# A change to a kernel

A Trainium2 kernel in Tile for eight cores. Each change is traced through the code before it is run; then its result is given, and at the end why.

## The inputs

From the reference program:

~~~python
D_MODEL = 1024
BATCH = 1
SEQ = 512
DEPTH = 2
GRID_W = 64
CTX_LEN = 256
EPS = 1e-6
N_MOD = 6
POOL_GROUPS = 4
POOL_GDIM = D_MODEL // 16
POOL_DIM = POOL_GROUPS * POOL_GDIM
POOL_WINDOWS = (2, 4, 8, 16)
SSD_HEADS = 4
SSD_HEAD_DIM = 64
SSD_INNER = SSD_HEADS * SSD_HEAD_DIM
SSD_GROUPS = 2
SSD_STATE = 64
SSD_CONV = 5
SSD_CHUNK = 128
SSD_DIRS = 2
SSD_XBC = SSD_INNER + 2 * SSD_GROUPS * SSD_STATE
SSD_PROJ = SSD_INNER + SSD_XBC + SSD_DIRS * SSD_HEADS
ATTN_HEADS = 4
ATTN_KV_HEADS = 2
HEAD_DIM = 128
ATTN_REP = ATTN_HEADS // ATTN_KV_HEADS
ATTN_DIM = ATTN_HEADS * HEAD_DIM
KV_DIM = ATTN_KV_HEADS * HEAD_DIM
ATTN_PROJ = ATTN_DIM + 2 * KV_DIM
Q_BLOCK = 128
ROPE_THETA = 10000.0
D_MIX = POOL_DIM + SSD_INNER + ATTN_DIM
D_IN = POOL_DIM + SSD_PROJ + ATTN_PROJ
D_FF = -(-(8 * D_MODEL) // (3 * 256)) * 256
kernel_name = 'hybrid_pool_ssd_gqa_dit_block'
_drawn_inputs = setup_float32
def setup_float32(seed: int = 0) -> dict:
    key = jax.random.key(0)
    ks = jax.random.split(key, 24)
    f32 = jnp.float32
    def nrm(k, shape, scale):
        return jax.random.normal(k, shape, f32) * scale
    dt0 = jnp.exp(jax.random.uniform(ks[13], (DEPTH, SSD_DIRS, SSD_HEADS), f32, math.log(1e-3), math.log(1e-1)))
    return {
        'x': nrm(ks[0], (BATCH, SEQ, D_MODEL), 1.0),
        'c': nrm(ks[1], (BATCH, D_MODEL), 1.0),
        'ctx': nrm(ks[2], (BATCH, CTX_LEN, D_MODEL), 1.0),
        'c_ctx': nrm(ks[3], (D_MODEL,), 1.0),
        'norm1_w': 1.0 + nrm(ks[4], (DEPTH, D_MODEL), 0.05),
        'norm2_w': 1.0 + nrm(ks[5], (DEPTH, D_MODEL), 0.05),
        'w_mod': nrm(ks[6], (DEPTH, D_MODEL, N_MOD * D_MODEL), 0.5 * D_MODEL ** -0.5),
        'b_mod': nrm(ks[7], (DEPTH, N_MOD * D_MODEL), 0.02),
        'w_in': nrm(ks[8], (DEPTH, D_MODEL, D_IN), D_MODEL ** -0.5),
        'pool_w': nrm(ks[9], (DEPTH, POOL_GROUPS, POOL_GDIM, POOL_GDIM), POOL_GDIM ** -0.5),
        'pool_scale': 1.0 + nrm(ks[10], (DEPTH, POOL_DIM), 0.1),
        'conv_w': nrm(ks[11], (DEPTH, SSD_CONV, SSD_XBC), SSD_CONV ** -0.5),
        'conv_b': nrm(ks[12], (DEPTH, SSD_XBC), 0.02),
        'dt_bias': dt0 + jnp.log(-jnp.expm1(-dt0)),
        'a_log': jnp.log(jax.random.uniform(ks[14], (DEPTH, SSD_DIRS, SSD_HEADS), f32, 1.0, 16.0)),
        'd_skip': 1.0 + nrm(ks[15], (DEPTH, SSD_DIRS, SSD_HEADS), 0.1),
        'ssd_norm_w': 1.0 + nrm(ks[16], (DEPTH, SSD_INNER), 0.05),
        'q_norm_w': 1.0 + nrm(ks[17], (DEPTH, HEAD_DIM), 0.05),
        'k_norm_w': 1.0 + nrm(ks[18], (DEPTH, HEAD_DIM), 0.05),
        'w_out': nrm(ks[19], (DEPTH, D_MIX, D_MODEL), D_MIX ** -0.5),
        'w1': nrm(ks[20], (DEPTH, D_MODEL, D_FF), D_MODEL ** -0.5),
        'w3': nrm(ks[21], (DEPTH, D_MODEL, D_FF), D_MODEL ** -0.5),
        'w2': nrm(ks[22], (DEPTH, D_FF, D_MODEL), D_FF ** -0.5),
    }
def setup_float32(seed=0):
    import zlib
    import numpy as np
    out = dict(_drawn_inputs(seed))
    spreads = {}
    factors = {'ctx': 4.852,
     'norm1_w': 3.055,
     'pool_scale': 2.761,
     'conv_b': 8.0,
     'd_skip': 8.0,
     'ssd_norm_w': 5.096,
     'q_norm_w': 8.0,
     'k_norm_w': 8.0}
    for name, (base, spread) in spreads.items():
        noise = np.random.default_rng([zlib.crc32(name.encode()), seed]).standard_normal(out[name].shape)
        drawn = base * np.exp(spread * noise) if base else spread * noise
        out[name] = jnp.asarray(drawn.astype(out[name].dtype))
    for name, factor in factors.items():
        out[name] = (out[name] * factor).astype(out[name].dtype)
    return out
def setup_inputs():
    return {k: jnp.asarray(v).astype(jnp.bfloat16) for k, v in setup_float32(0).items()}
~~~

## The kernel

This version passes the check below. Parts that the changes do not touch are left out, as marked.

~~~python
import numpy as np
import ml_dtypes
import concourse.bass as bass
from concourse import mybir
BF = mybir.dt.bfloat16
F32 = mybir.dt.float32
AF = mybir.ActivationFunctionType
OP = mybir.AluOpType
AX = mybir.AxisListType
GRP = [list(range(8))]
EPS = 1e-6
NEG = -1.0e30
# ... lines 13 to 94 left out
def kernel(tc, ins, outs):
    nc = tc.nc
    pe, dve, act, gp, sp = nc.tensor, nc.vector, nc.scalar, nc.gpsimd, nc.sync
# ... lines 98 to 103 left out
    with contextlib.ExitStack() as es:
        cpool = es.enter_context(tc.sbuf_pool(name="const", bufs=1))
        wp = es.enter_context(tc.sbuf_pool(name="weights", bufs=1))
        ap_ = es.enter_context(tc.sbuf_pool(name="acts", bufs=1))
        tp = es.enter_context(tc.sbuf_pool(name="tmp", bufs=2))
        ps = es.enter_context(tc.psum_pool(name="psum", bufs=4))
        def psS(shape, dt=F32, tag="s", bufs=4):
            return ps.tile(shape, dt, name=tag, tag=tag, bufs=bufs)
        def psB(shape, dt=F32):
            return ps.tile(shape, dt, name="b", tag="b", bufs=2)
# ... lines 114 to 134 left out
        ident = cpool.tile([128, 128], BF, name="ident")
        ones = cpool.tile([128, 128], BF, name="ones")
# ... lines 137 to 158 left out
        def wpieces(l, nm):
            dct, c0, c1 = {"wxb": (wxb, 512, 1032), "wkv": (wkv, 1544, 2056), "wq": (wq, 1032, 1544), "wpz": (wpz, 0, 512)}[nm]
# ... lines 161 to 171 left out
        for (c0, n, off) in ((0, 64, bass.ds(hs_r * 64, 64)), (64, 64, bass.ds(g_r * 64 + 256, 64)), (128, 128, slice(384, 512))):
# ... lines 173 to 260 left out
        AS = {}
        def mod_as(l, which):
            sc = mod[l][:, (1 + 3 * which) * 8:(2 + 3 * which) * 8]
            A = cpool.tile([128, 8, 2], F32, name=f"A{l}{which}")
# ... lines 265 to 271 left out
        xsT = ap_.tile([128, 8, 96], F32, name="xsT")
# ... lines 273 to 276 left out
        for q in range(2):
# ... lines 278 to 280 left out
            qs = slice(4 * q, 4 * q + 4)
# ... lines 282 to 288 left out
        wrm = cpool.tile([128, 512], BF, name="wrm")
# ... lines 290 to 294 left out
        def stats(src, n, nsplit=1, sq=None):
            if sq is None:
                sq = tp.tile([128, 8, 96], BF, name="sq")
                m = 8 // nsplit
                for q in range(nsplit):
                    act.activation(sq[:, q * m:(q + 1) * m, 0:n], src[:, q * m:(q + 1) * m], AF.Square)
            pss = psS([128, 96])
            for k in range(8):
                pe.matmul(pss[:, 0:n], onesd[:], sq[:, k, 0:n], start=(k == 0), stop=(k == 7))
            rs = tp.tile([128, 96], F32, name="rs")
            rstd(rs[:, 0:n], pss[:, 0:n], 1.0, "rsl")
            return rs
        br1 = lambda a, ci, n: a[:, :, ci].unsqueeze(2).to_broadcast([128, 8, n])
        def adaln_half(src, H, T1, h, A, S, dst, lo, pre, rs):
# ... lines 309 to 315 left out
            for ci, a0, a1 in regs:
                o = dst[:, :, a0:a1] if lo is None else t1[:, :, a0:a1]
                dve.tensor_tensor(o, t1[:, :, a0:a1], br1(S, ci, a1 - a0), OP.add)
            if lo is not None:
                act.copy(dst, t1)
                gp.tensor_tensor(lo, t1, dst, OP.subtract)
        def pre_k(src, T, T1, h, kk, A):
            ks = slice(4 * kk, 4 * kk + 4)
            H = T // 2
            for ci, a0, a1 in [(0, 0, 32)] + ([(1, 32, 48)] if H == 48 else []):
                if h is None:
                    v = lambda a: a[:, ks, 0:T].rearrange("p k (h t) -> p k h t", h=2)[:, :, :, a0:a1]
                    dve.tensor_tensor(v(T1), v(src), A[:, ks, ci].unsqueeze(2).unsqueeze(3).to_broadcast([128, 4, 2, a1 - a0]), OP.mult)
                else:
                    v = lambda a: a[:, ks, h * H + a0:h * H + a1]
                    dve.tensor_tensor(v(T1), v(src), A[:, ks, ci].unsqueeze(2).to_broadcast([128, 4, a1 - a0]), OP.mult)
        def fin_k(T1, H, h, kk, rs, S, dst):
            ks = slice(4 * kk, 4 * kk + 4)
            t1 = T1[:, ks, h * H:(h + 1) * H]
            dve.tensor_tensor(t1, t1, rs.unsqueeze(1).to_broadcast([128, 4, H]), OP.mult)
            for ci, a0, a1 in [(0, 0, 32)] + ([(1, 32, 48)] if H == 48 else []):
                dve.tensor_tensor(dst[:, ks, a0:a1], t1[:, :, a0:a1], S[:, ks, ci].unsqueeze(2).to_broadcast([128, 4, a1 - a0]), OP.add)
# ... lines 338 to 340 left out
        def layer_consts(l):
            c2 = cpool.tile([96, 2, 128], F32, name="c2", tag="c2")
            s2 = cpool.tile([96, 2, 128], F32, name="s2", tag="s2")
            cos = tf[0:96, TF_COS:TF_COS + 128]
            sin = tf[0:96, TF_SIN:TF_SIN + 128].rearrange("p (a f t) -> p a f t", a=2, f=2)
            for j in range(2):
                w = qkw[:, j, l]
                gp.tensor_tensor(c2[:, j], cos, w, OP.mult)
                for hf in range(2):
                    w_ = w.rearrange("p (a f t) -> p a f t", a=2, f=2)[:, :, 1 - hf]
                    gp.tensor_tensor(s2[:, j].rearrange("p (a f t) -> p a f t", a=2, f=2)[:, :, hf], sin[:, :, hf], w_, OP.mult)
            C6[l], S6[l] = c2, s2
        def conv_consts(l):
            pcw = psS([128, 16], BF)
            pe.transpose(pcw[:, 0:6], cwst[0:6, l, 0:128], ident[0:6, 0:6])
            pe.transpose(pcw[:, 8:14], cwst[0:6, l, 128:256], ident[0:6, 0:6])
            cwc = cpool.tile([128, 16], F32, name=f"cwc{l}")
            cwb = cpool.tile([128, 2], BF, name=f"cwb{l}")
            cbs = cpool.tile([128, 2], F32, name=f"cbs{l}")
# ... lines 360 to 363 left out
            def pe_part():
                pcb = psS([128, 1])
                pe.matmul(pcb[:], tb[:, TB_SELC:TB_SELC + 128], cwb[:, 0:1], start=True, stop=True)
                return pcb
            def dve_part(pcb):
                cwm = cpool.tile([128, 2, 5, 128], BF, name="cwm", tag="cwm")
                for k in range(5):
                    (gp if l else dve).tensor_scalar(cwm[:, 0, k], ident[:], cwc[:, k:k + 1], None, OP.mult)
                for k in range(5):
                    (gp if l else dve).tensor_scalar(cwm[:, 1, k], tb[:, TB_SELC:TB_SELC + 128], cwc[:, 8 + k:9 + k], None, OP.mult)
                cw[l], cbias[l] = cwm, cbs
                hm = tp.tile([128, 3, 8], F32, name="hm")
                dve.tensor_tensor(hm[:], hv[:, :, l * 8:(l + 1) * 8],
                                  tf[:, TF_OHB:TF_OHB + 8].unsqueeze(1).to_broadcast([128, 3, 8]), OP.mult)
                h3 = cpool.tile([128, 3], F32, name=f"h3{l}")
# ... lines 379 to 381 left out
            def act_part():
                ea = cpool.tile([128, 1], F32, name=f"ea{l}")
                act.activation(ea[:], hsel[l][:, 1:2], AF.Exp)
                ncA[l] = ea
            return pe_part, dve_part, act_part
        def fold_consts(l):
            pp = psS([128, 4], BF)
            pe.transpose(pp[:], psc[0:4, l], ident[0:4, 0:4])
            sc_ = cpool.tile([128, 4], F32, name=f"scol{l}")
            dve.tensor_copy(sc_[:], pp[:])
            psl = cpool.tile([64, 4], F32, name=f"psl{l}")
            dve.tensor_copy(psl[:], pp[0:64, :])
            scol[l] = sc_
            pscl[l] = psl
        xpad = ap_.tile([128, 2, 776], BF, name="xpad")
# ... lines 397 to 403 stand in the diff
        ysrc = ap_.tile([64, 8, 96], BF, name="ysrc")
        gp.memset(ysrc[:], 0.0)
        def table(name):
            act.preload_act_table_set(name)
        pidv = nc.vector.partition_id()
        dirv = pidv % 2
        FW, BW = (4, 5, 0, 1, 2, 3), (5, 4, 3, 2, 1, 0)
# ... lines 411 to 415 left out
        rs0 = stats(xsT[:], 96, sq=sq0)
        warm(8)
        load_wo(0)
        hi = ap_.tile([128, 8, 96], BF, name="hi")
        lo = ap_.tile([128, 8, 96], BF, name="lo")
        T1 = new_t1()
        mod_red(0, 0, 16)
        mod_as(0, 0)
        hv48 = lambda a, h: a[:, :, 48 * h:48 * h + 48]
        for l in range(2):
            last = l == 1
            A, S = AS[l, 0]
            if l == 0:
                for h in range(2):
                    adaln_half(hv48(xsT, h), 48, T1, h, A, S, None, None, True, None)
# ... lines 431 to 441 stand in the diff
                for j in range(4):
                    o = (pxx[:, 0], pxx[:, 1], pbc[:, 0], pcd[:, 0:96])[j]
                    for k in range(8):
# ... lines 445 to 461 stand in the diff
            xBr = ap_.tile([128, 8, 96], BF, name="xBr")
            Cr = ap_.tile([128, 8, 96], BF, name="Cr")
            dtr = ap_.tile([96, 8, 8], F32, name="dtr")
            with tc.collective(replica_groups=GRP, shared_outs=[xBr[:], Cr[:], dtr[:]], sems=3) as cc:
                s0, s1, s2 = cc.sems
                cc.remote_dma_broadcast_einops(xBr[:], xBs[:], remote_sem=s0, rearrange="R p S f -> S p R f")
                cc.remote_dma_broadcast_einops(Cr[:], Cs[:], remote_sem=s1, repeat="R p f -> S p R f")
                cc.remote_dma_broadcast_einops(dtr[:], dts[:], remote_sem=s2, repeat="R p f -> S p R f")
# ... lines 470 to 472 left out
            hls = (hi, lo) if HL[l] else (hi,)
            nh = len(hls)
            def proj(o, p, w, c0, c1, ks=range(8)):
                for k in ks:
                    pe.matmul(o, p[:, k], w[:, k, c0:c1], start=(k == 0 and p is hi), stop=(k == 7 and p is hls[-1]))
            sm = lambda nm, dt=F32, n=6: tp.tile([128, n], dt, name=nm, bufs=1)
            pq = psS([96, 512])
            proj(pq[:], hi, wq[l], 0, 512)
# ... lines 481 to 485 left out
            pk = psS([96, 256])
            for p in hls:
                proj(pk[:], p, wkv[l], 0, 256)
            for j, src in enumerate((xBr, Cr)):
                v = src[:].rearrange("p r (h t) -> p (r h) t", h=2)
                gp.tensor_copy(xpad[:, j, 2:514].rearrange("p (a t) -> p a t", t=32), v[:, :, 0:32])
                gp.tensor_copy(xpad[:, j, 518:774].rearrange("p (a t) -> p a t", t=16), v[:, :, 32:48])
# ... lines 493 to 500 left out
            def rope(eng, h0, n, src):
                j = 1 if h0 else 0
                r1 = tp.tile([96, n, 128], F32, name=f"r1{j}", tag=f"r{j}")
                r2 = tp.tile([96, n, 128], F32, name=f"r2{j}", tag=f"r{j}")
                eng.tensor_tensor(r1[:], src, C6[l][:, j].unsqueeze(1).to_broadcast([96, n, 128]), OP.mult)
                s5 = S6[l][:, j].rearrange("p (a f t) -> p a f t", a=2, f=2)
                for hf in range(2):
                    eng.tensor_tensor(v5(r2[:])[:, :, :, hf], v5(src)[:, :, :, 1 - hf],
                                      s5[:, :, hf].unsqueeze(1).to_broadcast([96, n, 2, 32]), OP.mult)
                yield
                eng.tensor_tensor(r1[:], r1[:], r2[:], OP.add)
                yield
                rkb = rk[:, h0:h0 + n].unsqueeze(2).to_broadcast([96, n, 128])
                if HL[l]:
                    eng.tensor_tensor(r2[:], r1[:], rkb, OP.mult)
# ... lines 516 to 518 left out
                else:
                    eng.tensor_tensor(qkh[:, h0:h0 + n], r1[:], rkb, OP.mult)
                    yield
                yield
            hold[0] = act.copy(qcp[:], pq[:].rearrange("p (h c) -> p h c", c=128))
# ... lines 524 to 528 left out
            for h in range(4):
                act.activation(sqk[:, h], qcp[:, h], AF.Square, accum_out=ssk[:, h:h + 1])
            rstd(rk[:, 0:4], ssk[:, 0:4], 1.0 / 128.0, "rql")
            act.copy(kcp[:], pk[:].rearrange("p (h c) -> p h c", c=128))
            rq = rope(dve, 0, 4, qcp[:])
            next(rq)
            pv_ = psS([96, 256])
            for k in range(8):
                pe.matmul(pv_[:], hi[:, k], wkv[l][:, k, 256:512], start=(k == 0), stop=(k == 7))
            dto = tp.tile([96, 8, 8], F32, name="dto", bufs=1)
            dtt = tp.tile([96, 8], F32, name="dtt", bufs=1)
            dve.tensor_tensor(dto[:], dtr[:], tf[0:96, TF_OHB:TF_OHB + 8].unsqueeze(1).to_broadcast([96, 8, 8]), OP.mult)
            dve.tensor_reduce(dtt[:], dto[:], axis=AX.X, op=OP.add)
            pdt = psS([128, 6])
# ... lines 543 to 551 left out
            dve.scalar_tensor_tensor(ab[:], vdt[:], -1.0, vdt[:], OP.mult, OP.max)
            act.activation(ex[:], ab[:], AF.Exp, scale=-1.0)
            act.activation(ln[:], ex[:], AF.Ln, bias=1.0)
            for h in range(2):
                act.activation(sqk[:, h], kcp[:, h], AF.Square, accum_out=ssk[:, 4 + h:5 + h])
            rstd(rk[:, 4:6], ssk[:, 4:6], 1.0 / 128.0, "rkl")
            for _ in rope(gp, 4, 2, kcp[:]):
# ... lines 559 to 561 left out
            dve.tensor_scalar(a_[:], dt_[:], ncA[l][:, 0:1], -1.0, OP.mult, OP.mult)
            def conv(j):
                pc = psB([128, 1024])
                for c0, o, n in ((0, 0, 512), (512, 516, 256)):
                    for k in range(5):
                        pe.matmul(pc[:, c0:c0 + n], cw[l][:, j, k], xpad[:, j, o + k:o + k + n], start=(k == 0), stop=(k == 4))
                return pc
            pcX = conv(0)
            pcs = psS([128, 2, 6])
            pe.matmul(pcs[:, 0], tf[:, TF_TRI:TF_TRI + 128], a_[:], start=True, stop=True)
            pe.matmul(pcs[:, 1], onesf[:], a_[:], start=True, stop=True)
            tms = ap_.tile([96, 8, 160], BF, name="tms")
            zr = tp.tile([96, 256], F32, name="zr", bufs=1)
            act.copy(tms[:, :, 0:128].rearrange("p (v r) c -> p v r c", v=2),
                     pv_[:].rearrange("p (v c) -> p v c", v=2).unsqueeze(2).to_broadcast([96, 2, 4, 128]))
# ... lines 577 to 582 left out
            dve.tensor_tensor(c18[:, :, 2], res[:], c18[:, :, 1], OP.subtract)
            dve.tensor_tensor(dd[:], pcs[:, 1], csl[:], OP.subtract)
            act.activation(Dd[:], dd[:], AF.Exp)
            act.activation(et[:], pcs[:, 1], AF.Exp)
            next(rq)
            ppz = psS([96, 512])
            for k in range(8):
                pe.matmul(ppz[:], hi[:, k], wpz[l][:, k, 0:512], start=(k == 0), stop=(k == 7))
# ... lines 591 to 598 stand in the diff
            atk = [ap_.tile([128, 8, 96], BF, name=f"atk{j}") for j in range(nh)]
            for j, src in enumerate((qkh, qkl)[0:nh]):
                pTq = psS([128, 4, 96], BF)
                for h in range(4):
                    pe.transpose(pTq[:, h], src[:, h], ident[0:96, 0:96])
                dve.tensor_copy(atq[:, :, 48 * j:48 * j + 48], pTq[:].rearrange("p h (f t) -> p (h f) t", f=2))
            for j, src in enumerate((qkh, qkl)[0:nh]):
                pTk = psS([128, 2, 96], BF)
                for h in range(2):
                    pe.transpose(pTk[:, h], src[:, 4 + h], ident[0:96, 0:96])
                (act.copy if j == 0 else dve.tensor_copy)(
                    atk[j][:].rearrange("p (v r) t -> p v r t", v=2), pTk[:].unsqueeze(2).to_broadcast([128, 2, 4, 96]))
            table("silu_and_others")
            XB = ap_.tile([128, 768], BF, name="XB")
            Cc = ap_.tile([128, 768], BF, name="Cc")
            zs = ap_.tile([96, 256], F32, name="zs")
            pcC = conv(1)
            act.activation(XB[:], pcX[:, 0:768], AF.Silu, bias=cbias[l][:, 0:1])
            act.activation(Cc[:], pcC[:, 0:768], AF.Silu, bias=cbias[l][:, 1:2])
            act.activation(zs[:], zr[:], AF.Silu)
# ... lines 619 to 623 left out
            aqr = ap_.tile([128, 8, 48 * nh], BF, name="aqr", tag="hr00")
            akr = [ap_.tile([128, 8, 96], BF, name=f"akr{j}") for j in range(nh)]
            tmr = ap_.tile([96, 8, 160], BF, name="tmr", tag="hr10")
            with tc.collective(replica_groups=GRP, shared_outs=[aqr[:], tmr[:]] + [a[:] for a in akr], sems=2 + nh) as cc:
                jobs = [(tmr, tms), (aqr, atq), (akr[0], atk[0])] + ([(akr[1], atk[1])] if nh == 2 else [])
                for sem, (o, i_) in zip(cc.sems, jobs):
                    cc.remote_dma_broadcast_einops(o[:], i_[:], remote_sem=sem, rearrange="R p S f -> S p R f")
                for sem, (o, i_) in zip(cc.sems, jobs):
                    cc.wait_inc(sem, 16, acquire=[o[:]])
            pX = psS([128, 6, 128], BF)
            for i in range(6):
                pe.transpose(pX[:, i], XB[:, i * 128:(i + 1) * 128], ident[:])
            Xp = tp.tile([128, 6, 64], BF, name="Xp", bufs=1)
            Xd = tp.tile([128, 6, 64], BF, name="Xd", bufs=1)
            Bt = tp.tile([128, 6, 64], BF, name="Bt", bufs=1)
            dve.tensor_copy(Bt[:], pX[:, :, 64:128])
            dve.tensor_tensor(Xp[:], pX[:, :, 0:64], dt_[:].unsqueeze(2).to_broadcast([128, 6, 64]), OP.mult)
            dve.tensor_tensor(Xd[:], Xp[:], Dd[:].unsqueeze(2).to_broadcast([128, 6, 64]), OP.mult)
            p3f = p3[:].rearrange("k j t -> k (j t)")
# ... lines 643 to 668 stand in the diff
            qc = ap_.tile([128, 2, 384], BF, name="qc")
            for j in range(nh):
                hold[0] = dve.tensor_copy(qc[:, j, 0:256].rearrange("p (r t) -> p r t", t=32), aqr[:, :, 48 * j:48 * j + 32])
                dve.tensor_copy(qc[:, j, 256:384].rearrange("p (r t) -> p r t", t=16), aqr[:, :, 48 * j + 32:48 * j + 48])
            if l == 0:
                load_wmod(0, 2048, 6144)
                load_w13(l, 0)
# ... lines 676 to 679 left out
            def scores(qt):
                if qt < 2:
                    qv = lambda j: qc[:, j, qt * 128:(qt + 1) * 128]
                    kv = lambda j, c: akr[j][:, 4 * c:4 * c + 4]
                    pA = psB([128, 2, 512])
                    chunks = [(c, pA[:, c, 0:384]) for c in range(2)]
                    pv = pA[:, :, 0:384]
                    Pd = P_all[:, qt].rearrange("p (c r) t -> p c (r t)", c=2)
                else:
                    qv = lambda j: qc[:, j, 256:384]
                    kv = lambda j, c: akr[j][:].rearrange("p r (h t) -> p r h t", h=2)[:, :, :, 32:48]
                    pA = psS([128, 256])
                    chunks = [(0, pA[:])]
                    pv = pA[:].rearrange("p (a t) -> p a t", t=16)
                    Pd = P_all[:, 2].rearrange("p r (h t) -> p (r h) t", h=2)[:, :, 32:48]
                for c, o in chunks:
                    pe.matmul(o, qv(0), kv(0, c), start=True, stop=(nh == 1))
                    if nh == 2:
                        pe.matmul(o, qv(0), kv(1, c), start=False, stop=False)
                        pe.matmul(o, qv(1), kv(0, c), start=False, stop=True)
                sco[qt] = (pv, Pd)
            mxs, rss, dgs = {}, {}, {}
            def smax(qt):
                mx = tp.tile([128, 1], F32, name=f"mx{qt}", bufs=1)
                dve.tensor_reduce(mx[:], sco[qt][0], axis=AX.XY, op=OP.max)
                nm = tp.tile([128, 1], F32, name=f"nm{qt}", bufs=1)
                i = dve.tensor_scalar(nm[:], mx[:], -sc, None, OP.mult)
                mxs[qt] = nm
                return i
            def sexp(qt):
                pv, Pd = sco[qt]
                rss[qt] = tp.tile([128, 1], F32, name=f"rs{qt}", bufs=1)
                act.activation(Pd, pv, AF.Exp, scale=sc, bias=mxs[qt][:, 0:1], accum_out=rss[qt][:])
            def sdiag(qt):
                rr = tp.tile([128, 1], F32, name=f"rr{qt}", bufs=1)
                dve.reciprocal(rr[:], rss[qt][:])
                dg = tp.tile([128, 128], BF, name=f"dg{qt}", bufs=1)
                dve.tensor_scalar(dg[:], ident[:], rr[:, 0:1], None, OP.mult)
                dgs[qt] = dg
            def transp(qt, engs):
                for q4 in range(2):
                    pTt = psS([96, 4, 128])
                    for r in range(4):
# ... lines 723 to 731 stand in the diff
                                         Pst[64:128, bass.ds(b0, 1)].rearrange("p o c -> p (o c)"),
                                         et[64:128, bass.ds(b0, 1)],
                                         pst[64:128, bass.ds(b0, 1)].rearrange("p o c -> p (o c)"), OP.mult, OP.add)
            smax(0)
            sexp(0)
            scores(1)
            Pb = tp.tile([128, 6, 64], BF, name="Pb", bufs=1)
            dve.tensor_copy(Pb[64:128], Pst[64:128])
            M = tp.tile([128, 768], BF, name="M", tag="sq")
            dve.tensor_tensor(M[:, 0:512], pSs[0][:], E[:, 0:512], OP.mult)
            smax(1)
            sexp(1)
            dve.tensor_tensor(M[:, 512:768], pSs[1][:], E[:, 512:768], OP.mult)
            sdiag(0)
            pys = [psS([64, 512]), psS([64, 256])]
            for i in range(4 if last else 6):
# ... lines 748 to 758 stand in the diff
            u = tmr[:, :, 128:160]
            pe.matmul(pP[:], pm(0), u, start=True, stop=False)
            pe.matmul(pP[:, 1:8], pm(1), u[:, 0:7], start=False, stop=False)
            pe.matmul(pP[:, 0:7], pm(2), u[:, 1:8], start=False, stop=False)
            pe.matmul(pP[:, 0:1], pm(3), u[:, 0:1], start=False, stop=False)
            pe.matmul(pP[:, 7:8], pm(4), u[:, 7:8], start=False, stop=True)
            pls = ap_.tile([96, 8, 32], BF, name="pls")
            act.copy(pls[:], pP[:])
            if not last:
                scores(2)
            yv = ysrc[:].rearrange("p r (h t) -> p (r h) t", h=2)
            dve.scalar_tensor_tensor(yv[:, :, 0:32], XB[0:64, 0:512].rearrange("p (a t) -> p a t", t=32),
                                     hsel[l][0:64, 2:3], pys[0][:].rearrange("p (a t) -> p a t", t=32), OP.mult, OP.add)
            if not last:
                dve.scalar_tensor_tensor(yv[:, :, 32:48], XB[0:64, 512:768].rearrange("p (a t) -> p a t", t=16),
                                         hsel[l][0:64, 2:3], pys[1][:].rearrange("p (a t) -> p a t", t=16),
                                         OP.mult, OP.add)
            ysr = ap_.tile([64, 8, 96], BF, name="ysr")
            plr = ap_.tile([96, 8, 32], BF, name="plr")
            if l == 0:
                mod_mm(0, 16, 48, "0b")
                mb = cpool.tile([128, 8, 64], F32, name="modr", tag="modr")
            with tc.collective(replica_groups=GRP, shared_outs=[ysr[:], plr[:]] + ([mb[:]] if l == 0 else []), sems=3 - l) as cc:
                s1, s2 = cc.sems[0:2]
                cc.remote_dma_broadcast_einops(plr[:], pls[:], remote_sem=s2, rearrange="R p S f -> S p R f")
                cc.remote_dma_broadcast_einops(ysr[:], ysrc[:], remote_sem=s1, rearrange="R p S f -> S p R f")
                if l == 0:
                    cc.remote_dma_broadcast_einops(mb[:], modp[0, 16][:].rearrange("p a b -> p (a b)"), remote_sem=cc.sems[2],
                                                   repeat="R p f -> S p R f")
                    modp[0, 16] = mb
                cc.wait_inc(s1, 16, acquire=[ysr[:]])
# ... lines 790 to 796 stand in the diff
            sdiag(1)
            if l == 0:
                load_wmod(1, 0, 6144)
                hold[0] = None
            pv(0)
            transp(1, "ad")
            if not last:
                sdiag(2)
                pv(1)
                transp(2, "ad")
            pg = psS([96, 4, 64])
# ... lines 808 to 818 stand in the diff
                act.activation(gq[:, 128 * g:128 * g + 128], gt[:, 128 * g:128 * g + 128], AF.Square,
                               accum_out=gs[:, g:g + 1])
            pooled = ap_.tile([64, 4, 96], BF, name="pooled")
            act.copy(pooled[:], pp_[:])
            if l == 0:
                mod_red(0, 16, 48)
                mod_as(0, 1)
            gr = tp.tile([96, 2], F32, name="gr", bufs=1)
            rstd(gr[:], gs[:], 1.0 / 128.0, "grl")
            stg = ap_.tile([96, 4, 64], BF, name="stg")
# ... lines 829 to 840 stand in the diff
                                               rearrange="R p S f -> S p R f")
                cc.wait_inc(cc.sems[0], 16, acquire=[aor[:]])
            T = 64 if last else 96
            ppw = psS([64, 4, 96])
            for j in range(4):
                pe.matmul(ppw[:, j], pwst[:, l, j], pooled[:, j], start=True, stop=True)
            pmx = psS([128, 4, 96], BF)
            for j in range(4):
                pe.transpose(pmx[64:128, j], stg[:, j], ident[0:96, 0:96])
            mx8 = ap_.tile([128, 4, 96], BF, name="mx8")
            for p0, src, scl in ((0, ppw[:], pscl[l][:]), (64, pmx[64:128], scol[l][64:128])):
                if last:
                    dve.tensor_tensor(mx8[p0:p0 + 64, :, 0:64].rearrange("p j (h t) -> p j h t", h=2),
                                      src.rearrange("p j (h t) -> p j h t", h=2)[:, :, :, 0:32],
                                      scl.unsqueeze(2).unsqueeze(3).to_broadcast([64, 4, 2, 32]), OP.mult)
                else:
                    dve.tensor_tensor(mx8[p0:p0 + 64], src, scl.unsqueeze(2).to_broadcast([64, 4, 96]), OP.mult)
            pmo = [psS([128, 2, T]) for _ in range(4)]
            pof = lambda d: pmo[d // 2][:, d % 2]
            g1 = mod[l][:, 16:24]
            if last:
                xs1 = ap_.tile([128, 8, 64], F32, name="xs1")
                cur = xs1
            else:
                cur = xsT
            A2, S2 = AS[l, 1]
            T1 = new_t1()
            h2 = ap_.tile([128, 2, 8, 48], BF, name="h2")
# ... lines 869 to 872 left out
            for d in range(8):
# ... lines 874 to 876 left out
                if d % 2:
# ... lines 878 to 880 left out
                    for ci, a0, a1 in ((0, 0, 32), (1, 32, 48))[0:1 if last else 2]:
                        dve.tensor_tensor(v(tg[:, :, 0:T], a0, a1), v(pmo[q][:], a0, a1),
                                          g1[:, 2 * q:2 * q + 2, ci].unsqueeze(2).unsqueeze(3).to_broadcast([128, 2, 2, a1 - a0]), OP.mult)
                    xo_ = xsT[:, 2 * q:2 * q + 2]
                    eng = dve if q == 3 else gp
                    if last:
# ... lines 887 to 889 left out
            H = T // 2
            for kk in range(2):
                pre_k(cur, T, T1, None, kk, A2)
            rs2 = stats(cur[:], T, 4)
            table("silu_and_others")
            for h in range(2):
                for kk in range(2):
                    fin_k(T1, H, h, kk, rs2[:, h * H:(h + 1) * H], S2, h2[:, h])
            NP = 8 * nt
            g2 = mod[l][:, 40:48]
            hrs = [[ap_.tile([128, 8, 4, nt], BF, name="hr", tag=f"hr{h}{kk}") for kk in range(2)] for h in range(2)]
            with tc.collective(replica_groups=GRP, shared_outs=[t[:] for hh in hrs for t in hh], sems=4) as cc:
                for i in range(4):
                    cc.remote_dma_broadcast_einops(hrs[i // 2][i % 2][:], h2[:, i // 2, 4 * (i % 2):4 * (i % 2) + 4, 0:nt],
                                                   remote_sem=cc.sems[i], repeat="R p k f -> S p R k f")
# ... lines 905 to 911 left out
            def ffn_up(half, hook=None):
                hr = hrs[half]
                G = tp.tile([128, 3, 384], BF, name="G", bufs=2)
# ... lines 915 to 922 left out
                def glu(f):
                    fn = fns[f]
                    p1, p3 = pp13[f, 0], pp13[f, 1]
# ... lines 926 to 951 left out
            def ffn_down(half, G, hook=None):
                ys = ap_.tile([128, 2, 8, 4, nt], BF, name="ys", tag=f"u{half}")
                for d in range(8):
                    pY = psS([128, 384])
                    for f in range(3):
                        fn = 128 if f < 2 else 96
                        pe.matmul(pY[:, 0:NP], w2[l][0:fn, f, d * 128:(d + 1) * 128], G[0:fn, f, 0:NP],
                                  start=(f == 0), stop=(f == 2))
                    dst = ys[:, d // 4, :, d % 4]
                    src = pY[:, 0:NP].rearrange("p (r t) -> p r t", t=nt)
                    if last:
                        if d % 2:
                            act.activation(dst, src, AF.Copy, scale=g2[:, d, 0:1])
                        else:
                            dve.tensor_scalar(dst, src, g2[:, d, 0:1], None, OP.mult)
                    else:
                        (act.copy if d % 2 else dve.tensor_copy)(dst, src)
                    if hook:
                        hook(d)
                return ys
            def new_yr(half):
                yrs[half] = [ap_.tile([128, 8, 4 * nt], BF, name="yr", tag=f"hr{half}{c}") for c in range(2)]
                return [t[:] for t in yrs[half]]
            def rs_send(cc, sems, half, ys):
                for c in range(2):
                    cc.remote_dma_broadcast_einops(yrs[half][c][:], ys[:, c].rearrange("p r d t -> p r (d t)"),
                                                   remote_sem=sems[c], rearrange="R p S f -> S p R f")
# ... lines 979 to 981 left out
            def ffn_rs(half, ys):
                with tc.collective(replica_groups=GRP, shared_outs=new_yr(half), sems=2) as cc:
                    rs_send(cc, cc.sems, half, ys)
                    rs_wait(cc, cc.sems, half)
            def ffn_add(half, c, src, xo):
                d0 = 4 * c
                cs_ = cur[:, d0:d0 + 4, H * half:H * half + H]
                if last:
# ... lines 990 to 992 left out
                for ci, a0, a1 in ((0, 0, 32), (1, 32, 48)):
                    dve.tensor_tensor(tg[:, :, a0:a1], src[:, :, a0:a1],
                                      g2[:, d0:d0 + 4, ci].unsqueeze(2).to_broadcast([128, 4, a1 - a0]), OP.mult)
# ... lines 996 to 1001 left out
            def ffn_sum(half, c, xo):
                pR = psS([128, 4, nt])
                for r in range(8):
                    pe.matmul(pR[:].rearrange("p d t -> p (d t)"), ident[:], yrs[half][c][:, r], start=(r == 0), stop=(r == 7))
                ffn_add(half, c, pR[:], xo)
            def new_xo():
                return tp.tile([128, 8, 32], BF, name="xo") if last else None
            def out_tr(xo, ot, c):
                po = psB([32, 4, 128], BF)
                for k in range(4):
                    pe.transpose(po[:, k], xo[:, 4 * c + k], ident[:])
                (act.copy if c else dve.tensor_copy)(ot[:], po[:].rearrange("p k c -> p (k c)"))
# ... lines 1014 to 1017 left out
            def out_send(cc, c, sem, orr, ot):
                cc.remote_dma_broadcast_einops(orr[c][:], ot[c][:], remote_sem=sem, repeat="R p f -> S p R f")
# ... lines 1020 to 1022 left out
            c1 = {}
            def up0(f):
                if f == 0:
                    layer_consts(1)
                    c1["pe"], c1["dve"], c1["act"] = conv_consts(1)
                elif f == 1:
                    c1["dve"](c1["pe"]())
# ... lines 1030 to 1032 left out
            G0 = ffn_up(0, None if last else up0)
            ys0 = ffn_down(0, G0)
            ffn_rs(0, ys0)
            xo0 = new_xo()
            if not last:
                T1 = new_t1()
                def up1(f):
                    if f < 2:
                        ffn_red(0, f, None)
                        pre_k(xsT, 96, T1, 0, f, AS[1, 0][0])
                G1 = ffn_up(1, up1)
                table("natural_log_exp_and_others")
# ... lines 1045 to 1061 stand in the diff
                    cs4 = slice(4 * c, 4 * c + 4)
                    pR = psB([128, 4, nt])
                    for r in range(8):
                        pe.matmul(pR[:].rearrange("p d t -> p (d t)"), ident[:], yrs[1][c][:, r], start=(r == 0), stop=(r == 7))
# ... lines 1066 to 1073 stand in the diff
                    fin_k(T1, 48, 1, kk, rs[:, 0:48], S, hv48(hi, 1))
                for ks in ((0, 1, 2, 3), (4, 5, 6, 7)):
                    for j in (0, 1):
                        for k in ks:
# ... lines 1078 to 1083 stand in the diff
                G1 = ffn_up(1, lambda f: ffn_red(0, f, xo0) if f < 2 else None)
                ys1 = ffn_down(1, G1)
                ot0 = new_ot()
                for c in range(2):
                    out_tr(xo0, ot0[c], c)
                orr = out_tiles(0)
                with tc.collective(replica_groups=GRP, shared_outs=new_yr(1) + [orr[0][:], orr[1][:]], sems=4) as cc:
                    rs_send(cc, cc.sems, 1, ys1)
# ... lines 1092 to 1113 left out
~~~

## The check

Each version is built for the chip and then run in the instruction-level simulator with its race detector on. The run must end, and the outputs must be finite and agree with the reference within bounds. A version can fail by a data race, a semaphore race, a deadlock, NaN or inf, wrong values, a read of memory that it has not written, or a refusal by the build. The simulator fills memory that was never written with NaN and refuses most reads of bytes that still belong to an earlier tile. Tile gives a tile its slot at its first write; tiles of one tag take their slots in the order in which the code first writes them, while other ready work may be reordered; a deadlock over slots is found when the kernel is built.

## Change 1, to the kernel above

~~~diff
--- before.py
+++ after.py
@@ -397,7 +397,9 @@
         gp.memset(xpad[:], 0.0)
         P_all = ap_.tile([128, 3, 8, 96], BF, name="P_all")
         gp.memset(P_all[:, 2], 0.0)
-        nones = cpool.tile([3, 128], BF, name="nones")
+        nones = cpool.tile([128, 128], BF, name="nones")
+        p3 = cpool.tile([128, 6, 128], BF, name="p3")
+        gp.memset(p3[:], 0.0)
         gp.memset(nones[:], -1.0)
         Pst = ap_.tile([128, 6, 64], F32, name="Pst")
         gp.memset(Pst[:], 0.0)
@@ -431,11 +433,11 @@
                 for h in range(2):
                     adaln_half(hv48(xsT, h), 48, T1, h, A, S, hv48(hi, h), hv48(lo, h) if HL[0] else None, False,
                                rs0[:, 48 * h:48 * h + 48])
-            xBs = ap_.tile([128, 8, 96], BF, name="xBs")
-            Cs = ap_.tile([128, 96], BF, name="Cs")
             dts = ap_.tile([96, 8], F32, name="dts")
             W = wxb[l]
             if l == 0:
+                xBs = ap_.tile([128, 8, 96], BF, name="xBs")
+                Cs = ap_.tile([128, 96], BF, name="Cs")
                 pxx = psS([128, 2, 96])
                 pbc = psS([128, 2, 96])
                 pcd = psS([128, 104])
@@ -445,17 +447,18 @@
                         pe.matmul(o, W[:, k, 128 * j:128 * j + 128], hi[:, k], start=(k == 0), stop=(k == 7))
             else:
                 pxx, pbc, pcd = proj1
-            xd = xBs[:].rearrange("p (j m d) t -> p j m d t", j=2, m=2)
-            for m in range(2):
-                dve.tensor_copy(xd[0:64, :, m], pxx[64 * m:64 * m + 64].unsqueeze(2).to_broadcast([64, 2, 2, 96]))
-                act.copy(xBs[64:128, 4 * m:4 * m + 4], pbc[64 * m:64 * m + 64, 0].unsqueeze(1).to_broadcast([64, 4, 96]))
+            if l == 0:
+                xd = xBs[:].rearrange("p (j m d) t -> p j m d t", j=2, m=2)
+                for m in range(2):
+                    dve.tensor_copy(xd[0:64, :, m], pxx[64 * m:64 * m + 64].unsqueeze(2).to_broadcast([64, 2, 2, 96]))
+                    act.copy(xBs[64:128, 4 * m:4 * m + 4], pbc[64 * m:64 * m + 64, 0].unsqueeze(1).to_broadcast([64, 4, 96]))
+                dve.tensor_copy(Cs[:], pcd[:, 0:96])
             pdr = pcd[0:96, 96:104]
             for k in range(8):
                 pe.matmul(pdr, hi[:, k], W[:, k, 512:520], start=(k == 0), stop=(not HL[l] and k == 7))
             if HL[l]:
                 for k in range(8):
                     pe.matmul(pdr, lo[:, k], W[:, k, 512:520], start=False, stop=(k == 7))
-            dve.tensor_copy(Cs[:], pcd[:, 0:96])
             dve.tensor_copy(dts[:], pdr)
             if l == 0:
                 cc_pe, cc_dve, cc_act = conv_consts(0)
@@ -591,8 +594,7 @@
             p3p = psS([3, 6, 128], BF)
             for j in range(6):
                 pe.transpose(p3p[:, j], c18[:, j], ident[:])
-            p3 = tp.tile([3, 6, 128], BF, name="p3", bufs=1)
-            dve.tensor_copy(p3[:], p3p[:])
+            dve.tensor_copy(p3[0:3], p3p[:])
             act.copy(tms[:, :, 128:160], ppz[:, 0:256].rearrange("p (s c) -> p s c", s=8))
             act.copy(zr[:], ppz[:, 256:512])
             atq = ap_.tile([128, 8, 48 * nh], BF, name="atq", tag="u1")
@@ -643,26 +645,11 @@
             pL = psB([128, 1024])
             for c0, c1 in ((0, 4), (4, 6)):
                 o = pL[:, c0 * 128:c1 * 128]
-                pe.matmul(o, ones[0:3], p3f[:, c0 * 128:c1 * 128], start=True, stop=False)
+                pe.matmul(o, ones[:], p3f[:, c0 * 128:c1 * 128], start=True, stop=False)
                 pe.matmul(o, ident[:], tb[:, TB_TRI:TB_TRI + 128].unsqueeze(1).to_broadcast([128, c1 - c0, 128]),
                           start=False, stop=False)
                 for j in range(c0, c1):
                     pe.matmul(pL[:, j * 128:(j + 1) * 128], p3[:, j], nones[:], start=False, stop=(j == c1 - 1))
-            pFs = [psS([128, 512]), psS([128, 256])]
-            for c0, c1 in ((0, 512), (512, 768)):
-                pe.matmul(pFs[c0 // 512][64:128], ones[0:3, 0:64], p3f[:, c0:c1], start=True, stop=True)
-            pst = psS([128, 6, 64])
-            for i in range(6):
-                pe.matmul(pst[64:128, i], Bt[:, i], Xd[:, i], start=True, stop=True)
-            pSs = [psS([128, 512]), psS([128, 256])]
-            for i in range(6):
-                pe.matmul(pSs[i // 4][:, (i % 4) * 128:(i % 4 + 1) * 128], XB[64:128, i * 128:(i + 1) * 128],
-                          Cc[64:128, i * 128:(i + 1) * 128], start=True, stop=True)
-            E = tp.tile([128, 768], BF, name="E", tag="G", bufs=2)
-            F = tp.tile([128, 768], BF, name="F", tag="G", bufs=2)
-            act.activation(E[:], pL[:, 0:768], AF.Exp)
-            for c0, c1 in ((0, 512), (512, 768)):
-                act.activation(F[64:128, c0:c1], pFs[c0 // 512][64:128], AF.Exp)
             sc = 128.0 ** -0.5
             nq = 2 if last else 3
             PT = ap_.tile([96, 8, 384], BF, name="PT", tag="u0")
@@ -723,9 +710,24 @@
                         pe.matmul(pTt[:, r], P_all[:, qt, 4 * q4 + r], dgs[qt][:], start=True, stop=True)
                     cp = act.copy if engs[q4] == "a" else dve.tensor_copy
                     cp(PT[:, 4 * q4:4 * q4 + 4, qt * 128:(qt + 1) * 128], pTt[:])
+            scores(0)
+            pFs = [psS([128, 512]), psS([128, 256])]
+            for c0, c1 in ((0, 512), (512, 768)):
+                pe.matmul(pFs[c0 // 512][64:128], ones[:, 0:64], p3f[:, c0:c1], start=True, stop=True)
+            pst = psS([128, 6, 64])
+            for i in range(6):
+                pe.matmul(pst[64:128, i], Bt[:, i], Xd[:, i], start=True, stop=True)
+            pSs = [psS([128, 512]), psS([128, 256])]
+            for i in range(6):
+                pe.matmul(pSs[i // 4][:, (i % 4) * 128:(i % 4 + 1) * 128], XB[64:128, i * 128:(i + 1) * 128],
+                          Cc[64:128, i * 128:(i + 1) * 128], start=True, stop=True)
+            E = tp.tile([128, 768], BF, name="E", tag="G", bufs=2)
+            F = tp.tile([128, 768], BF, name="F", tag="G", bufs=2)
+            act.activation(E[:], pL[:, 0:768], AF.Exp)
+            for c0, c1 in ((0, 512), (512, 768)):
+                act.activation(F[64:128, c0:c1], pFs[c0 // 512][64:128], AF.Exp)
             Cd = tp.tile([128, 768], BF, name="Cd", tag="sq")
             gp.tensor_tensor(Cd[64:128], Cc[64:128], F[64:128], OP.mult)
-            scores(0)
             for k in range(5):
                 b0, b1 = blk(k), blk(k + 1)
                 dve.scalar_tensor_tensor(Pst[64:128, bass.ds(b1, 1)].rearrange("p o c -> p (o c)"),
@@ -748,11 +750,15 @@
                 o = pys[i // 4][:, (i % 4) * 128:(i % 4 + 1) * 128]
                 pe.matmul(o, Pb[64:128, i], Cd[64:128, i * 128:(i + 1) * 128], start=True, stop=False)
                 pe.matmul(o, Xp[:, i], M[:, i * 128:(i + 1) * 128], start=False, stop=True)
-            NQ = nq * 128
+            aos = ap_.tile([128, 8, 48], BF, name="aos")
             def pv(qt):
                 qs = slice(qt * 128, (qt + 1) * 128)
+                pO = psB([128, 128])
                 for r in range(8):
-                    pe.matmul(pO[:, qs], tmr[:, r, 0:128], PT[:, r, qs], start=(r == 0), stop=(r == 7))
+                    pe.matmul(pO[:], tmr[:, r, 0:128], PT[:, r, qs], start=(r == 0), stop=(r == 7))
+                n = 32 if qt < 2 else 16
+                dst = aos[:, 4 * qt:4 * qt + 4, 0:32] if qt < 2 else aos[:, :, 32:48]
+                (dve.tensor_copy if qt == nq - 1 else act.copy)(dst, pO[:].rearrange("p (r t) -> p r t", t=n))
             transp(0, "ad" if last else "aa")
             pm = lambda m: tb[0:96, TB_POOL + 96 * m:TB_POOL + 96 * (m + 1)]
             pP = psS([96, 8, 32])
@@ -790,7 +796,6 @@
                 cc.wait_inc(s2, 16, acquire=[plr[:]])
                 if l == 0:
                     cc.wait_inc(cc.sems[2], 16, acquire=[mb[:]])
-            pO = psB([128, 384])
             if not last:
                 hold[0] = smax(2)
                 sexp(2)
@@ -808,11 +813,12 @@
             for h in range(4):
                 for d in range(2):
                     pe.matmul(pg[:, h], ysr[:, 2 * h + d], ident[0:64, 0:64], start=(d == 0), stop=(d == 1))
+            gt = tp.tile([96, 256], F32, name="gt", tag="r1")
+            dve.tensor_tensor(gt[:], pg[:].rearrange("p h c -> p (h c)"), zs[:], OP.mult)
+            pv(nq - 1)
             pp_ = psS([64, 4, 96], BF)
             for j in range(4):
                 pe.transpose(pp_[:, j], plr[:, 2 * j:2 * j + 2].rearrange("p a c -> p (a c)"), ident[0:96, 0:96])
-            gt = tp.tile([96, 256], F32, name="gt", tag="r1")
-            dve.tensor_tensor(gt[:], pg[:].rearrange("p h c -> p (h c)"), zs[:], OP.mult)
             gq = tp.tile([96, 256], F32, name="gq", tag="r1")
             gs = tp.tile([96, 2], F32, name="gs", bufs=1)
             for g in range(2):
@@ -829,12 +835,7 @@
             dve.tensor_tensor(stg[:].rearrange("p (g h) c -> p g h c", g=2),
                               gt[:].rearrange("p (g h c) -> p g h c", g=2, h=2),
                               gr[:].unsqueeze(2).unsqueeze(3).to_broadcast([96, 2, 2, 64]), OP.mult)
-            pv(nq - 1)
             nt = 32 if last else 48
-            aos = ap_.tile([128, 8, 48], BF, name="aos")
-            act.copy(aos[:, :, 0:32], pO[:, 0:256].rearrange("p (r t) -> p r t", t=32))
-            if not last:
-                dve.tensor_copy(aos[:, :, 32:48], pO[:, 256:384].rearrange("p (r t) -> p r t", t=16))
             aor = ap_.tile([128, 8, 48], BF, name="aor")
             with tc.collective(replica_groups=GRP, shared_outs=[aor[:]], sems=1) as cc:
                 cc.remote_dma_broadcast_einops(aor[:, :, 0:nt], aos[:, :, 0:nt], remote_sem=cc.sems[0],
@@ -1045,17 +1046,36 @@
                 c1["act"]()
                 hi = ap_.tile([128, 8, 96], BF, name="hi")
                 A, S = AS[1, 0]
-                ys1 = ffn_down(1, G1)
-                ffn_rs(1, ys1)
-                rs1 = stats(hv48(xsT, 0), 48)
-                for kk in range(2):
-                    fin_k(T1, 48, 0, kk, rs1[:, 0:48], S, hv48(hi, 0))
                 pxx, pbc, pcd = psS([128, 2, 96]), psS([128, 2, 96]), psS([128, 104])
                 proj1 = (pxx, pbc, pcd)
                 po = lambda j, h: (pxx[:, 0], pxx[:, 1], pbc[:, 0], pcd[:, 0:96])[j][:, 48 * h:48 * h + 48]
+                xBs = ap_.tile([128, 8, 96], BF, name="xBs")
+                Cs = ap_.tile([128, 96], BF, name="Cs")
+                def evac1(h):
+                    xd = xBs[:].rearrange("p (j m d) t -> p j m d t", j=2, m=2)
+                    hs_ = slice(48 * h, 48 * h + 48)
+                    for m in range(2):
+                        dve.tensor_copy(xd[0:64, :, m, :, hs_], pxx[64 * m:64 * m + 64, :, hs_].unsqueeze(2).to_broadcast([64, 2, 2, 48]))
+                        act.copy(xBs[64:128, 4 * m:4 * m + 4, hs_], pbc[64 * m:64 * m + 64, 0, hs_].unsqueeze(1).to_broadcast([64, 4, 48]))
+                    dve.tensor_copy(Cs[:, hs_], pcd[:, hs_])
+                st1 = {}
+                def dn1(d):
+                    if d == 0:
+                        st1["sq"] = tp.tile([128, 8, 96], BF, name="sq")
+                        act.activation(st1["sq"][:, :, 0:48], hv48(xsT, 0), AF.Square)
+                    elif d == 2:
+                        st1["rs"] = stats(None, 48, sq=st1["sq"])
+                    elif d in (4, 6):
+                        fin_k(T1, 48, 0, d // 2 - 2, st1["rs"][:, 0:48], S, hv48(hi, 0))
+                ys1 = ffn_down(1, G1, dn1)
+                ffn_rs(1, ys1)
                 for j in range(4):
                     for k in range(8):
                         pe.matmul(po(j, 0), wxb[1][:, k, 128 * j:128 * j + 128], hi[:, k, 0:48], start=(k == 0), stop=(k == 7))
+                evac1(0)
+                pwm = psB([128, 512])
+                for _ in range(5):
+                    pe.matmul(pwm[:], ident[:], wrm[:], start=True, stop=True)
                 sq = tp.tile([128, 8, 96], BF, name="sq")
                 pss = psS([128, 96])
                 for c in range(2):
@@ -1066,8 +1086,12 @@
                     ffn_add(1, c, pR[:], None)
                     act.activation(sq[:, cs4, 0:48], xsT[:, cs4, 48:96], AF.Square)
                     pre_k(xsT, 96, T1, 1, c, A)
+                pwm = psB([128, 512])
                 for k in range(8):
                     pe.matmul(pss[:, 0:48], onesd[:], sq[:, k, 0:48], start=(k == 0), stop=(k == 7))
+                    if k in (3, 7):
+                        for _ in range(2):
+                            pe.matmul(pwm[:], ident[:], wrm[:], start=True, stop=True)
                 rs = tp.tile([128, 96], F32, name="rs")
                 rstd(rs[:, 0:48], pss[:, 0:48], 1.0, "rsl")
                 for kk in range(2):
@@ -1078,6 +1102,8 @@
                             pe.matmul(po(j, 1), wxb[1][:, k, 128 * j:128 * j + 128], hi[:, k, 48:96],
                                       start=(k == 0 and j == 0), stop=(k == 7 and j == 1))
                 for j in (2, 3):
+                    if j == 3:
+                        evac1(1)
                     for k in range(8):
                         pe.matmul(po(j, 1), wxb[1][:, k, 128 * j:128 * j + 128], hi[:, k, 48:96], start=(k == 0), stop=(k == 7))
             else:
~~~

### Trace

1. The diff, hunk by hunk.
 - Constants: `nones` grows from 3 to 128 rows; `p3` becomes a `cpool` tile [128, 6, 128], zeroed once.
 - Layer head: `xBs` and `Cs` are created and filled there only for `l == 0`; the `Cs` copy moves ahead of the `pdr` matmuls.
 - `p3` copy: now writes `p3[0:3]`.
 - `pL` matmul: uses `ones[:]`, K = 128. The `pFs`/`pst`/`pSs`/`E`/`F` block leaves this place.
 - The block returns below `transp`, with `scores(0)` ahead of it.
 - `pv(qt)`: takes its own `psB([128, 128])` and copies into `aos`.
 - The shared `pO` is removed (tag "b").
 - `gt` and `pv(nq - 1)` move ahead of `pp_`; the old `aos` copies go.
 - Layer-0 tail: `xBs`, `Cs`, `evac1`, `dn1`; `ffn_down` gets a hook; `evac1(0)` and `pwm` matmuls are added.
 - More `pwm` matmuls around the `onesd` sum.
 - `evac1(1)` is added inside the `for j in (2, 3)` loop.

2. `p3` and `nones`. `gp.memset(p3[:], 0.0)` covers all 128 rows, then `p3[0:3]` takes the three transposed rows. `p3[:, j]` as stationary is K = 128, M = 128 against `nones` [128, 128], so rows 3 to 127 add 0 × -1 = 0. Is `ones[:]` full? The tile is [128, 128], but its fill is left out; rows 0 to 2 alone are shown in use. With zero `p3` rows any finite fill gives zero. Layer 1 rewrites only rows 0 to 2, so the zeros stay. `p3` costs 1536 bytes per partition in either pool, and `nones` keeps 256. The `p1, p3 =` in `glu` is local to that function.

3. Tag "b", two slots, order in a layer: `pcX`, `pcC`, `pL`, `scores(0)`, `scores(1)`, then `pO` per `pv`. Can `scores(0)` ahead of `E` block? `pL` takes the slot of `pcX`, freed by the Silu into `XB`; `scores(0)` takes that of `pcC`, freed by the Silu into `Cc`. `scores(1)` needs `pL` freed by `E`, and `E` stands before it in the code and reads only what the `pL` matmuls wrote. `pv(0)` needs `sexp(0)`, `pv(1)` needs `sexp(1)`, and both are already issued. In layer 0 `pv(2)` needs the copy out of the first `pO`. No cycle.

4. Tag "s", four slots: `pX`, `pFs[0]`, `pFs[1]`, `pst`, `pSs[0]`, `pSs[1]`. `pSs[0]` takes the slot of `pX`, whose readers are the `Bt` copy and `Xp`. `pSs[1]` takes the slot of `pFs[0]`, freed by the first `F` activation, which reads only `pFs[0]` and stands behind the `E` activation. The moved block keeps this sequence, and `scores(0)` uses tag "b". It closes.

5. `aos`. For `qt = 0` the output is `aos[:, 0:4, 0:32]`, from `pO` as 4 × 32; for `qt = 1` it is `aos[:, 4:8, 0:32]`; for `qt = 2` it is `aos[:, :, 32:48]`, from 8 × 16. Layer 0 sends 48 columns, all written; layer 1 sends `nt = 32`, written by `qt` 0 and 1. The `pO` accumulation runs `start` at r = 0 and `stop` at r = 7 in a bank of its own.

6. `dn1`. At d = 0 it squares `hv48(xsT, 0)` into `sq[:, :, 0:48]`; at d = 2 `stats(None, 48, sq=...)` sums those columns over k = 0..7; at d = 4 and 6 `fin_k` gets kk = 0 and 1 and writes `hi` columns 0 to 47. `T1` half 0 comes from `up1` at f = 0 and 1, earlier. The `pss` of `stats` falls between `pY` tiles and is read by `rstd`. The projection into columns 0 to 47 follows after `ffn_rs`. It closes.

7. `evac1(0)`. With `po(j, 0)` for j = 0..3 run, `pxx[:, :, 0:48]`, `pbc[:, 0, 0:48]` and `pcd[:, 0:48]` are written; the copies read exactly those. The `xBs` destination matches the source broadcast, [64, 2, 2, 48].

8. `pwm`. Each is a complete start/stop matmul of 512 columns, one bank, never read; release needs only its writer. The order is `pwm`, `pR` for c = 0, `pR` for c = 1, `pwm`, each freed by earlier instructions. The s tiles `pxx`, `pbc`, `pcd` and `pss` fill the four slots with no fifth between them. No deadlock.

9. Does `evac1(1)` read only written columns? First the loop `for j in (0, 1)` writes `po(0, 1)` and `po(1, 1)`, that is `pxx` columns 48 to 95. Then `for j in (2, 3)`: at j = 2 the eight matmuls write `po(2, 1)`, which is `pbc[:, 0, 48:96]`. At j = 3, `if j == 3: evac1(1)` runs before the k loop. Its last line is `dve.tensor_copy(Cs[:, hs_], pcd[:, hs_])` with `hs_ = slice(48, 96)`. The writer of those bytes is `po(3, 1)`, that is `pcd[:, 0:96][:, 48:96]`, issued only in the k loop after the call.

10. Is there an earlier writer of `pcd[:, 48:96]`? `po(3, 0)` wrote columns 0 to 47; `pdr`, columns 96 to 103, comes in the next layer. Nothing else names that `pcd`. Can dependency tracking move the copy behind the matmuls? It records accesses in code order, so the copy comes first and the j = 3 matmuls are writes after a read. A second copy of `Cs` would overwrite the half that this one fills, but for `l == 1` the head now skips it under `if l == 0`. The slot of `pcd` was used by earlier s tiles such as `pY` [128, 384], whose bytes cover columns 48 to 95. Those bytes still belong to that earlier tile, or were never written under `pcd`.

11. Bank bits do not help: the PSUM page of the Trainium skill says that `first_mm` clears bits and leaves data, so the `start` of `po(3, 0)` leaves columns 48 to 95 holding whatever was there.

12. Weighing: steps 2 to 8 close. Step 9 is certain on every schedule, since program order itself puts the read before the only write. The simulator is expected to refuse the VectorE read of `pcd[:, 48:96]` at the end of layer 0, before any stale value reaches an output. NaN or wrong values would come only later, through `Cs` and the broadcast to `Cr`.

Verdict before the run: it reads memory that it has not written, or goes out of bounds (chance of passing: 3 in 100).

### Result

The version read memory that it had not written, or went out of bounds.

~~~text
concourse.bass_interp.WorkerFailure: Worker process crashed during simulation: 1 (exit code 1), 2 (exit code 1), 3 (exit code 1), 4 (exit code 1), 5 (exit code 1), 6 (exit code 1), 7 (exit code 1), 8 (exit code 1)
Worker 1 raised RuntimeError: Attempt to read data for psum tensor s_1434 (id: 86) accessed memory that's potentially conflicting with
- s_1486 (line 111, id: 94)
(The other workers' errors are in this exception's `raised`, and on stderr.)
~~~

## Trying a fix

Steps 9 and 10 found it: s_1434 is `pcd`, and s_1486 is likely the `pY` of d = 6, created later but written first, still owning columns 48 to 95. The repair must copy each half of `Cs` only after its `po(3, h)` matmuls; the `xBs` copies may stay.

~~~diff
--- before.py
+++ after.py
@@ -1058,5 +1058,4 @@
                         dve.tensor_copy(xd[0:64, :, m, :, hs_], pxx[64 * m:64 * m + 64, :, hs_].unsqueeze(2).to_broadcast([64, 2, 2, 48]))
                         act.copy(xBs[64:128, 4 * m:4 * m + 4, hs_], pbc[64 * m:64 * m + 64, 0, hs_].unsqueeze(1).to_broadcast([64, 4, 48]))
-                    dve.tensor_copy(Cs[:, hs_], pcd[:, hs_])
                 st1 = {}
                 def dn1(d):
@@ -1074,4 +1073,5 @@
                         pe.matmul(po(j, 0), wxb[1][:, k, 128 * j:128 * j + 128], hi[:, k, 0:48], start=(k == 0), stop=(k == 7))
                 evac1(0)
+                dve.tensor_copy(Cs[:, 0:48], pcd[:, 0:48])
                 pwm = psB([128, 512])
                 for _ in range(5):
@@ -1107,4 +1107,5 @@
                     for k in range(8):
                         pe.matmul(po(j, 1), wxb[1][:, k, 128 * j:128 * j + 128], hi[:, k, 48:96], start=(k == 0), stop=(k == 7))
+                dve.tensor_copy(Cs[:, 48:96], pcd[:, 48:96])
             else:
                 G1 = ffn_up(1, lambda f: ffn_red(0, f, xo0) if f < 2 else None)
~~~

The second `Cs` copy now follows the eight matmuls of `po(3, 1)`, so every byte it reads has a writer; `evac1(1)` at j = 3 reads only `pxx` and `pbc`, both complete. No tile or slot is added, and `pdr` comes later in the code. Layer 1 has not yet run with the moved block, the 128-row `p3` and the left-out fill of `ones`, so a hidden fault there is the main risk, a small one by steps 2 to 5. Chance of passing: 87 in 100.

The patched version passed the check.

The pass bears the cause out, and the patch cures the fault: each half of `Cs` is copied after the matmuls that write it. Nothing the change set out to do is given up, since the `xBs` copies keep their place inside the j = 3 trip. The head of layer 1, after `pxx, pbc, pcd = proj1`, would also do for the second half. That s_1486 is the `pY` of d = 6 stays likely, and the cause does not rest on it; the patched version was not run on a chip.

## Why change 1 failed

The rule is the stated check: most reads of bytes that still belong to an earlier tile are refused, this VectorE copy's among them, and a tile gets its slot at its first write, not where `psS` is called. Before the change the layer head ran `dve.tensor_copy(Cs[:], pcd[:, 0:96])` in both layers, after all the `po` matmuls.

A chip would be harmed: code order makes the copy the earlier access, so half of `Cs` would be stale (not run).

The trace in hindsight. Both forecasts were right. Step 9 decided it, and step 10 added that no earlier writer of those columns exists and that the layer head no longer repeats the copy; both hold. Step 2 rested on the left-out fill of `ones` and needs it finite; the patched version keeps those operands, so its pass settles that for the check. It likewise settles steps 3, 4 and 8: the slot order of both tags built and ran. Step 10 left the earlier owner open ("such as `pY`"); the first try narrowed it to a likely one.

To carry over. When an evacuation helper is called inside the loop whose matmuls fill its sources, list for each source tile the trip that writes the columns read and check that it comes before the call. A copy deleted elsewhere in the same change leaves nothing to overwrite a stale read.
